# Attention value path: project latent keys to per-head values up front, then multiply the transposed probabilities by them directly

A Trainium2 kernel in Tile, reviewed for correctness before it was run.

## The reference

~~~python
import math
import jax
import jax.numpy as jnp
from jax import lax
import numpy as np
D_MODEL = 1024
BATCH = 1
SEQ = 512
DEPTH = 1
PLE_DIM = 256
N_ATT_HEADS = 8
ATT_HEAD_DIM = 64
ATT_WIDTH = N_ATT_HEADS * ATT_HEAD_DIM
KV_RANK = 128
N_IDX_HEADS = 8
IDX_HEAD_DIM = 64
TOPK_MAX = 256
Q_BLOCK = 128
D_CONV = 512
CONV_GROUPS = 8
CONV_K = 3
D_FF = 2816
FFN_CONV_K = 3
N_BRANCHES = 2
LN_EPS = 1e-5
DEEPNORM_ALPHA = (2.0 * DEPTH) ** 0.25
DEEPNORM_BETA = (8.0 * DEPTH) ** -0.25
IN_SPLITS = (ATT_WIDTH, KV_RANK, N_IDX_HEADS * IDX_HEAD_DIM, IDX_HEAD_DIM, N_IDX_HEADS,
             D_CONV, D_CONV, D_CONV, D_MODEL, D_MODEL)
IN_WIDTH = sum(IN_SPLITS)
kernel_name = "hybrid_dsa_shortconv_convffn_deepnorm_ple"
def _split_points():
    pts, acc = [], 0
    for w in IN_SPLITS[:-1]:
        acc += w
        pts.append(acc)
    return pts
def layer_norm(x, g, b):
    xf = x.astype(jnp.float32)
    mu = jnp.mean(xf, axis=-1, keepdims=True)
    var = jnp.mean(jnp.square(xf - mu), axis=-1, keepdims=True)
    y = (xf - mu) * lax.rsqrt(var + LN_EPS) * g.astype(jnp.float32) + b.astype(jnp.float32)
    return y.astype(x.dtype)
def rms_norm(x, g):
    xf = x.astype(jnp.float32)
    y = xf * lax.rsqrt(jnp.mean(jnp.square(xf), axis=-1, keepdims=True) + LN_EPS) * g.astype(jnp.float32)
    return y.astype(x.dtype)
def causal_dwconv(u, w, b):
    c = u.shape[-1]
    k = w.shape[0]
    out = lax.conv_general_dilated(
        u, w[:, None, :].astype(u.dtype), window_strides=(1,), padding=[(k - 1, 0)],
        dimension_numbers=('NWC', 'WIO', 'NWC'), feature_group_count=c)
    return out + b.astype(u.dtype)
def dsa_sparse_attention(q_lat, c_kv, q_idx, k_idx, w_idx):
    bsz, seq = c_kv.shape[0], c_kv.shape[1]
    topk = min(TOPK_MAX, seq // 4)
    n_blocks = seq // Q_BLOCK
    key_pos = jnp.arange(seq)
    att_scale = ATT_HEAD_DIM ** -0.5
    idx_scale = IDX_HEAD_DIM ** -0.5
    def to_blocks(a):
        return jnp.swapaxes(a.reshape((bsz, n_blocks, Q_BLOCK) + a.shape[2:]), 0, 1)
    def one_block(args):
        blk, qb, qib, wb = args
        q_pos = blk * Q_BLOCK + jnp.arange(Q_BLOCK)
        causal = key_pos[None, :] <= q_pos[:, None]
        raw = jnp.einsum('bqhd,bsd->bqhs', qib, k_idx).astype(jnp.float32) * idx_scale
        score = jnp.einsum('bqhs,bqh->bqs', jax.nn.relu(raw), wb.astype(jnp.float32))
        score = jnp.where(causal[None], score, -jnp.inf)
        _, sel = lax.top_k(score, topk)
        valid = sel <= q_pos[None, :, None]
        c_sel = jax.vmap(lambda c, i: c[i])(c_kv, sel)
        logits = jnp.einsum('bqhr,bqkr->bqhk', qb, c_sel).astype(jnp.float32) * att_scale
        logits = jnp.where(valid[:, :, None, :], logits, -jnp.inf)
        probs = jax.nn.softmax(logits, axis=-1).astype(c_sel.dtype)
        return jnp.einsum('bqhk,bqkr->bqhr', probs, c_sel)
    out = lax.map(one_block, (jnp.arange(n_blocks), to_blocks(q_lat), to_blocks(q_idx), to_blocks(w_idx)))
    return jnp.swapaxes(out, 0, 1).reshape((bsz, seq) + q_lat.shape[2:])
def setup_inputs(seed: int = 0) -> dict:
    key = jax.random.key(seed)
    ks = iter(jax.random.split(key, 40))
    f32 = jnp.float32
    def nrm(shape, scale):
        return jax.random.normal(next(ks), shape, f32) * scale
    def gain(shape):
        return 1.0 + 0.02 * jax.random.normal(next(ks), shape, f32)
    def bias(shape):
        return 0.02 * jax.random.normal(next(ks), shape, f32)
    L = DEPTH
    beta = DEEPNORM_BETA
    return {
        "x": jax.random.normal(next(ks), (BATCH, SEQ, D_MODEL), f32),
        "p": jax.random.normal(next(ks), (DEPTH, BATCH, SEQ, PLE_DIM), f32),
        "ln_emb_g": gain((D_MODEL,)),
        "ln_emb_b": bias((D_MODEL,)),
        "w_in": nrm((L, D_MODEL, IN_WIDTH), D_MODEL ** -0.5),
        "b_gate": bias((L, N_BRANCHES, D_MODEL)),
        "kv_norm_g": gain((L, KV_RANK)),
        "w_uk": nrm((L, N_ATT_HEADS, KV_RANK, ATT_HEAD_DIM), KV_RANK ** -0.5),
        "w_uv": nrm((L, N_ATT_HEADS, KV_RANK, ATT_HEAD_DIM), KV_RANK ** -0.5 * beta),
        "k_idx_ln_g": gain((L, IDX_HEAD_DIM)),
        "k_idx_ln_b": bias((L, IDX_HEAD_DIM)),
        "mix_conv_w": nrm((L, CONV_K, D_CONV), CONV_K ** -0.5),
        "mix_conv_b": bias((L, D_CONV)),
        "w_br_att": nrm((L, ATT_WIDTH, D_MODEL), ATT_WIDTH ** -0.5 * beta),
        "w_br_conv": nrm((L, D_CONV, D_MODEL), D_CONV ** -0.5 * beta),
        "w_o": nrm((L, D_MODEL, D_MODEL), D_MODEL ** -0.5 * beta),
        "ln1_g": gain((L, D_MODEL)),
        "ln1_b": bias((L, D_MODEL)),
        "w_ffn_up": nrm((L, D_MODEL, 2 * D_FF), D_MODEL ** -0.5),
        "ffn_conv_w": nrm((L, FFN_CONV_K, 2 * D_FF), FFN_CONV_K ** -0.5),
        "ffn_conv_b": bias((L, 2 * D_FF)),
        "w_ffn_down": nrm((L, D_FF, D_MODEL), D_FF ** -0.5 * beta),
        "w_ple_gate": nrm((L, D_MODEL, D_MODEL), D_MODEL ** -0.5),
        "b_ple_gate": bias((L, D_MODEL)),
        "w_ple": nrm((L, PLE_DIM, D_MODEL), PLE_DIM ** -0.5 * beta),
        "ln2_g": gain((L, D_MODEL)),
        "ln2_b": bias((L, D_MODEL)),
    }
def reference(x, p, ln_emb_g, ln_emb_b, w_in, b_gate, kv_norm_g, w_uk, w_uv, k_idx_ln_g, k_idx_ln_b,
              mix_conv_w, mix_conv_b, w_br_att, w_br_conv, w_o, ln1_g, ln1_b, w_ffn_up, ffn_conv_w,
              ffn_conv_b, w_ffn_down, w_ple_gate, b_ple_gate, w_ple, ln2_g, ln2_b):
    bsz, seq = x.shape[0], x.shape[1]
    split_points = _split_points()
    h = layer_norm(x, ln_emb_g, ln_emb_b)
    for i in range(DEPTH):
        proj = h @ w_in[i]
        (q_att, c_kv, q_idx, k_idx, w_idx, cv_b, cv_c, cv_x, g_att, g_conv) = jnp.split(proj, split_points, axis=-1)
        q_att = q_att.reshape(bsz, seq, N_ATT_HEADS, ATT_HEAD_DIM)
        c_kv = rms_norm(c_kv, kv_norm_g[i])
        q_lat = jnp.einsum('bshd,hrd->bshr', q_att, w_uk[i])
        q_idx = q_idx.reshape(bsz, seq, N_IDX_HEADS, IDX_HEAD_DIM)
        k_idx = layer_norm(k_idx, k_idx_ln_g[i], k_idx_ln_b[i])
        w_idx = w_idx * (N_IDX_HEADS ** -0.5)
        o_lat = dsa_sparse_attention(q_lat, c_kv, q_idx, k_idx, w_idx)
        att = jnp.einsum('bshr,hrd->bshd', o_lat, w_uv[i]).reshape(bsz, seq, ATT_WIDTH)
        conv_y = cv_b * causal_dwconv(cv_c * cv_x, mix_conv_w[i], mix_conv_b[i])
        merged = (jax.nn.sigmoid(g_att + b_gate[i, 0]) * (att @ w_br_att[i])
                  + jax.nn.sigmoid(g_conv + b_gate[i, 1]) * (conv_y @ w_br_conv[i]))
        h = layer_norm(DEEPNORM_ALPHA * h + merged @ w_o[i], ln1_g[i], ln1_b[i])
        gu = causal_dwconv(h @ w_ffn_up[i], ffn_conv_w[i], ffn_conv_b[i])
        g_ffn, u_ffn = jnp.split(gu, 2, axis=-1)
        ffn = (jax.nn.silu(g_ffn) * u_ffn) @ w_ffn_down[i]
        ple = jax.nn.sigmoid(h @ w_ple_gate[i] + b_ple_gate[i]) * (p[i] @ w_ple[i])
        h = layer_norm(DEEPNORM_ALPHA * h + ffn + ple, ln2_g[i], ln2_b[i])
    return h
_drawn_inputs = setup_inputs
def setup_inputs(seed=0):
    import zlib
    import numpy as np
    out = dict(_drawn_inputs(seed))
    spreads = {}
    factors = {'ln_emb_g': 2.675,
     'ln_emb_b': 2.842,
     'b_gate': 8.0,
     'kv_norm_g': 8.0,
     'w_uk': 3.701,
     'w_uv': 2.835,
     'k_idx_ln_g': 8.0,
     'k_idx_ln_b': 8.0,
     'mix_conv_b': 38.811,
     'w_br_att': 2.845,
     'ln1_g': 2.821,
     'ln1_b': 2.809,
     'ffn_conv_b': 7.129,
     'b_ple_gate': 64.0,
     'ln2_g': 7.835,
     'ln2_b': 7.848}
    for name, (base, spread) in spreads.items():
        noise = np.random.default_rng([zlib.crc32(name.encode()), seed]).standard_normal(out[name].shape)
        drawn = base * np.exp(spread * noise) if base else spread * noise
        out[name] = jnp.asarray(drawn.astype(out[name].dtype))
    for name, factor in factors.items():
        out[name] = (out[name] * factor).astype(out[name].dtype)
    return out
~~~

## The kernel before

This version passed the check below.

Parts that the change does not touch are left out, as marked.

~~~python
from contextlib import ExitStack
import concourse.bass as bass
import concourse.tile as tile
from concourse import mybir
from concourse._compat import with_exitstack
from concourse.masks import make_identity
F32 = mybir.dt.float32
F32R = mybir.dt.float32r
AF = mybir.ActivationFunctionType
OP = mybir.AluOpType
P = 128
S = 512
D = 1024
NB = S // P
KC = D // P
H = 8
R = 128
DFF = 2816
NF = DFF // P
PLE = 256
EPS = 1e-5
ALPHA = 2.0 ** 0.25
TOPK = 128
SCALE = 64 ** -0.5
WSCALE = 8 ** -0.5
NONCAUSAL = -3.0e38
PICKED = -3.4e38
LIMIT = -3.3e38
DROP = -1.0e30
NV_GATE, NV_MW, NV_MB, NV_FW, NV_FB, NV_EG, NV_EB = 0, 16, 28, 32, 164, 208, 216
NV = 224
class Chunk:
    def __init__(self, k, src, resident=False, lo="v", after=0, cols=1024, lead=None, tile_of=None):
        self.k, self.src, self.resident, self.lo_eng, self.after = k, src, resident, lo, after
        self.cols = slice(*cols) if isinstance(cols, tuple) else slice(0, cols)
# ... lines 36 to 40 left out
    def dma(self):
        if self.tile_of is not None:
            return
        self.raw = self.k.wpool.tile([P, 1024], F32, name=f"wr{self.n}", tag="wr", bufs=self.k.RAW)
        self.k.nc.sync.dma_start(self.raw[:, self.cols], self.src[:, self.cols])
    def split(self):
        k, nc = self.k, self.k.nc
        if self.tile_of is not None:
            self.raw = self.tile_of()
        if self.resident == "halves":
            self.parts = [[k.k2(f"w{x}{self.n}{i}", F32R) for x in "hl"] for i in range(2)]
            for i, (hi, lo) in enumerate(self.parts):
                raw = self.raw[:, 512 * i:512 * i + 512]
                nc.scalar.copy(hi, raw)
                k.low(self.lo_eng, lo, raw, hi)
            return
        if self.resident:
            self.hi = k.k4(f"wh{self.n}", F32R)
            self.lo = k.k4(f"wl{self.n}", F32R)
        else:
            self.hi = k.wpool.tile([P, 1024], F32R, name=f"wh{self.n}", tag="wh", bufs=k.WHL)
            self.lo = k.wpool.tile([P, 1024], F32R, name=f"wl{self.n}", tag="wl", bufs=k.WHL)
        hi, lo, raw = (t[:, self.cols] for t in (self.hi, self.lo, self.raw))
        nc.scalar.copy(hi, raw)
        k.low(self.lo_eng, lo, raw, hi)
    def rows(self, i):
        if self.resident == "halves":
            return self.parts[i]
        return [t[:, 512 * i:512 * i + 512] for t in (self.hi, self.lo)]
class Kern:
    RAW = 4
    WHL = 4
    LEAD = 3
    NK4 = 28
    SIDE_NS = 3600
    ATT_AT = (-2, 0, 2, 4, 6, 7, 8, 10, 12, 13, 14)
    def __init__(self, ctx, tc, a, out):
        self.ctx, self.tc, self.nc, self.a, self.out = ctx, tc, tc.nc, a, out
        self._n = 0
        self.wpool = ctx.enter_context(tc.tile_pool(name="wpool", bufs=1))
        self.main = ctx.enter_context(tc.tile_pool(name="main", bufs=1))
        self.small = ctx.enter_context(tc.tile_pool(name="small", bufs=1))
        self.psum = ctx.enter_context(tc.tile_pool(name="psum", bufs=1, space=bass.MemoryType.PSUM))
        self.dram = ctx.enter_context(tc.tile_pool(name="dram", bufs=1, space=bass.MemoryType.DRAM))
        ctx.enter_context(tc.manual_schedule())
    def counter(self):
        self._n += 1
        return self._n
    def k4(self, name, dt=F32, shape=(P, 1024)):
        return self.main.tile(list(shape), dt, name=name, tag="k4", bufs=self.NK4)
    def new_hT(self, name):
        self.hTt = [self.main.tile([P, 4, 2, S], F32R, name=f"{name}{i}", tag="hT", bufs=2) for i in range(2)]
        self.hT = [self.hTt[c // 4][:, c % 4] for c in range(KC)]
    def put_T(self, b, h, blocks):
        nc = self.nc
        tb = slice(b * P, (b + 1) * P)
        for g in range(2):
            t = self.ps("xT")
            for i in range(4):
                c = 4 * g + i
                nc.tensor.transpose(t[:, i * P:(i + 1) * P], h[:, c * P:(c + 1) * P], self.ident)
            hi, lo = (self.hTt[g][:, :, k, tb] for k in range(2))
            if b % 2 == 0:
                blocks[g, b // 2] = self.k4(f"hb{g}{b // 2}", F32, (P, 4, 256))
            x = blocks[g, b // 2][:, :, b % 2 * P:b % 2 * P + P]
            nc.scalar.copy(x, t.rearrange("p (c t) -> p c t", c=4))
            nc.scalar.copy(hi, x)
            nc.vector.tensor_tensor(lo, x, hi.bitcast(F32), op=OP.subtract)
    def k2(self, name, dt=F32, shape=(P, 512)):
        return self.main.tile(list(shape), dt, name=name, tag="k2", bufs=8)
    def ps(self, name):
        return self.psum.tile([P, 512], F32, name=f"{name}_{self.counter()}", tag="ps", bufs=8)
    def sm(self, name, shape, dt=F32, bufs=1):
        return self.small.tile(list(shape), dt, name=f"{name}_{self.counter()}", tag=name, bufs=bufs)
    def low(self, eng, lo, raw, hi):
        (self.nc.vector if eng == "v" else self.nc.gpsimd).tensor_tensor(lo, raw, hi.bitcast(F32), op=OP.subtract)
    def evac_split(self, hi, lo, src):
        self.nc.scalar.copy(hi, src)
        self.nc.vector.tensor_tensor(lo, src, hi.bitcast(F32), op=OP.subtract)
    def evac_split_by_pool(self, name, hi, lo, src):
# ... lines 121 to 123 left out
        self.nc.gpsimd.tensor_tensor(lo, t, hi.bitcast(F32), op=OP.subtract)
    def mm3(self, out, wh, wl, xh, xl, start, stop):
        t = self.nc.tensor
        t.matmul(out, wh, xh, start=start, stop=False)
# ... lines 128 to 169 left out
    def setup(self):
# ... lines 171 to 196 left out
        self.tri = self.k4("tri", F32, (P, S))
        nc.gpsimd.memset(self.tri, 0.0)
        nc.gpsimd.affine_select(self.tri[:, 384:], self.tri[:, 384:], pattern=[[-1, P]],
                                compare_op=OP.is_ge, fill=NONCAUSAL, base=0, channel_multiplier=1)
        self.madd = {0: self.sm("madd0", [P, P])}
        nc.gpsimd.memset(self.madd[0], 0.0)
        nc.gpsimd.affine_select(self.madd[0], self.madd[0], pattern=[[-1, P]],
                                compare_op=OP.is_ge, fill=DROP, base=0, channel_multiplier=1)
        for b in range(1, NB):
            self.madd[b] = self.sm(f"madd{b}", [P, (b + 1) * P])
    def start(self):
        nc, a = self.nc, self.a
        self.new_hT("hT")
        self.hdram = [self.dram.tile([P, D], F32, name=f"hsp{b}", tag=f"hsp{b}") for b in range(NB)]
        self.pwdram = [self.dram.tile([P, D], F32, name=f"psp{i}", tag=f"psp{i}") for i in range(3)]
        pw = [self.k4(f"pws{i}", F32, (P, 2, 512)) for i in range(3)]
        wx = [self.k4(f"wx{i}", F32R, (P, 2, 2, 200)) for i in range(4)]
        self.ckn = self.k4("ckn", F32R, (P, 2, NB, R))
        self.widx = [self.sm("widx", [P, H], bufs=4) for _ in range(NB)]
        rn, cks = {}, {}
        def stats(b, halves=(0, 1)):
            if 0 in halves:
                rn[b] = self.sm("st", [P, 2, 6], bufs=4), self.sm("mv", [P, 2], bufs=4)
            self.ln_stats(self.xb[b], rn[b][0], halves)
        def aggr(b):
            st, mv = rn[b]
            nc.vector.bn_aggr(mv, st)
            rn[b] = mv, self.rstd(mv[:, 1:2])
        def norm(b):
            x, (mv, r) = self.xb[b], rn[b]
            nc.vector.tensor_scalar(x, x, mv[:, 0:1], r, op0=OP.subtract, op1=OP.mult)
        def norm_by_scalar(b):
            mv, r, nmr = self.ln_aggr(rn[b][0])
            nc.scalar.activation(self.xb[b], self.xb[b], AF.Identity, bias=nmr, scale=r)
        def behind(b):
            nc.gpsimd.tensor_tensor(self.sm("behind", [P, 1], bufs=2), self.xb[b][:, :1], self.neghalf, op=OP.mult)
        xT = {}
        def turn(b):
            g = b // 2
            if b % 2 == 0:
                xT[g] = [self.ps("xT") for _ in range(4)]
            for c in range(KC):
                at = c % 2 * 256 + b % 2 * P
                nc.tensor.transpose(xT[g][c // 2][:, at:at + P], self.xb[b][:, c * P:(c + 1) * P], self.ident)
        hx = {}
        def affine(g, q):
# ... lines 243 to 256 left out
        emb = {}
        def ple(b, c, half=0):
            if c == 0:
                emb[half, b] = self.ps("ple")
            nc.tensor.matmul(emb[half, b], self.pT[:, c, b * P:(b + 1) * P], (self.wple, self.wple2)[half][:, c],
                             start=c == 0, stop=c == 1, skip_group_check=True)
        def ple_out(b, half=0):
            nc.scalar.copy(pw[2 * half + b // 2][:, b % 2], emb[half, b])
        def warm(n):
# ... lines 266 to 291 left out
        def small_norm(bs):
            n = len(bs)
            var = self.sm("kvar", [P, 2, n], bufs=2)
            mvs = []
            for i, b in enumerate(bs):
                o = cks[b]
                sq = self.k2(f"sq{b}")[:, :R]
                nc.scalar.activation(sq, o[:, :R], AF.Square, accum_out=var[:, 0, i:i + 1])
                nc.scalar.mul(self.widx[b], o[:, 192:200], WSCALE)
# ... lines 301 to 308 left out
            rf, vf = (t.rearrange("p a b -> p (a b)") for t in (r, var))
            nc.gpsimd.tensor_tensor(rf, vf, self.neghalf.to_broadcast([P, 2 * n]), op=OP.pow)
            def rest():
                for i, b in enumerate(bs):
                    o = cks[b]
                    kn = self.k2(f"kn{b}", F32, (P, 3, 64))
                    nc.vector.scalar_tensor_tensor(kn[:, 2], o[:, R:R + 64], mvs[i][:, 0:1], self.kig,
                                                   op0=OP.subtract, op1=OP.mult)
                    for k in range(2):
                        nc.vector.scalar_tensor_tensor(kn[:, k], kn[:, 2], r[:, 1, i:i + 1], self.kib,
                                                       op0=OP.mult, op1=OP.add)
                    cn = self.sm("cn", [P, R], bufs=4)
                    nc.vector.scalar_tensor_tensor(cn, o[:, :R], r[:, 0, i:i + 1], self.kvg, op0=OP.mult, op1=OP.mult)
                    nc.scalar.copy(self.ckn[:, 0, b], cn)
                    nc.gpsimd.tensor_tensor(self.ckn[:, 1, b], cn, self.ckn[:, 0, b].bitcast(F32), op=OP.subtract)
                    cks[b] = cn, kn
            return rest
        def small_T(b):
            cn, kn = cks[b]
            if b == 0:
                self.ck_ps, self.ki_ps = self.ps("ckT"), self.ps("kiT")
            tb = slice(b * P, (b + 1) * P)
            nc.tensor.transpose(self.ck_ps[:, tb], cn, self.ident)
            nc.tensor.transpose(self.ki_ps[:, tb], kn[:, :2].rearrange("p a d -> p (a d)"), self.ident)
        warm(16)
        for c in range(2):
            for b in range(3):
# ... lines 336 to 348 left out
        behind(1)
        wx_split(0, nc.gpsimd)
        wx_split(1, nc.gpsimd)
        aggr(2)
        wx_split(2, nc.gpsimd)
        wx_split(3, nc.gpsimd)
        for c in range(2):
# ... lines 356 to 410 left out
        self.small_keys = finish
    def fm(self, chunk, n=slice(0, S), nm="fm", o=None):
        o = self.ps(nm)[:, :n.stop - n.start] if o is None else o
        w = [t.rearrange("p (k m) -> p k m", k=KC) for t in (chunk.hi, chunk.lo)]
# ... lines 415 to 418 left out
    def plan(self):
# ... lines 420 to 424 left out
        self.nd = self.ns = 0
        def chunk(src, **kw):
            c = Chunk(self, src, **kw)
            self.chunks.append(c)
            return c
        def step(fn, ws=()):
            i = len(self.steps)
            for w in ws:
# ... lines 433 to 439 left out
        LATE = slice(P, S)
# ... lines 441 to 454 left out
        self.first_half = []
        def in_halves(fn, w):
            ab = [slice(0, 256), slice(256, S)]
            def first():
# ... lines 459 to 466 left out
        def scores(b, heads):
            SB = (b + 1) * P
            if b not in self.score:
                self.score[b] = self.k4(f"score{b}", F32, (P, SB))
            sc = self.score[b]
            os = self.mm3_pair([(self.ps("raw")[:, :SB], self.qiT[h // 2], self.kiT, h % 2) for h in heads],
                               slice((b - 1) * P, b * P), SB)
            for h, o in zip(heads, os):
                rl = self.k2(f"rl{b}_{h}")[:, :SB]
                nc.scalar.activation(rl, o, AF.Relu, scale=SCALE)
                prev = self.tri[:, S - SB:] if h == 0 else sc
                nc.vector.scalar_tensor_tensor(sc, rl, self.widx[b][:, h:h + 1], prev,
                                               op0=OP.mult, op1=OP.add)
        def topk(b):
            SB = (b + 1) * P
            cur = self.score[b]
            tmp = [self.k2(f"tk{b}_{i}")[:, :SB] for i in range(2)]
            for r in range(TOPK // 8):
                m8 = self.sm("m8", [P, 8], bufs=2)
                nc.vector.max(m8, cur)
                nxt = tmp[r % 2]
                nc.vector.match_replace(nxt, m8, cur, PICKED)
                cur = nxt
                yield 2.084 * SB + 395
            nc.vector.tensor_scalar(self.madd[b], cur, LIMIT, DROP, op0=OP.is_ge, op1=OP.mult)
            self.ready.add(b)
            yield SB
        def topks():
            for b in range(1, NB):
                yield from topk(b)
        self.ready = {0}
        self.side = topks()
        self.side_from = None
        self.kT = []
        def uk_prep():
            raw = self.k2("wuk_raw")
            nc.scalar.dma_start(raw, a["w_uk"])
            self.wuk = self.k4("wuk", F32R, (P, 2, 512))
            nc.scalar.copy(self.wuk[:, 0], raw)
            nc.gpsimd.tensor_tensor(self.wuk[:, 1], raw, self.wuk[:, 0].bitcast(F32), op=OP.subtract)
        def kproj():
            for j in range(4):
                o = self.ps("kT")
                js = slice(j * P, (j + 1) * P)
                self.mm3(o, self.wuk[:, 0, js], self.wuk[:, 1, js], self.ckT[:, 0], self.ckT[:, 1], True, True)
                t = self.k4(f"kT{j}", F32R, (P, 2, S))
                self.evac_split(t[:, 0], t[:, 1], o)
                self.kT.append(t)
        self.olat = {}
        self.attT = []
        def att_a(g, b):
            SB = (b + 1) * P
            qs = slice(b * P, (b + 1) * P)
            mx = self.sm("mx", [P, 4], bufs=2)
            sums = self.sm("sums", [P, 4], bufs=2)
            pt = [self.k4(f"p{g}_{b}_{i}", F32, (P, 2, S)) for i in range(2)]
            os = []
            for j in (2 * g, 2 * g + 1):
                os += self.mm3_pair([(self.ps("lg")[:, :SB], self.qaT[j], self.kT[j], i) for i in range(2)], qs, SB)
            for i in range(4):
                l = pt[i // 2][:, i % 2, :SB]
                nc.vector.tensor_tensor_reduce(l, os[i], self.madd[b], 1.0, -3.0e38, OP.add, OP.max,
                                               mx[:, i:i + 1])
            nmx = self.sm("nmx", [P, 4], bufs=2)
            nc.vector.tensor_scalar(nmx, mx, -SCALE, None, op0=OP.mult)
            for i in range(4):
                l = pt[i // 2][:, i % 2, :SB]
                nc.scalar.activation(l, l, AF.Exp, bias=nmx[:, i:i + 1], scale=SCALE,
                                     accum_out=sums[:, i:i + 1])
            rs = self.sm("rs", [P, 4], bufs=2)
            nc.vector.reciprocal(rs, sums)
            for i in range(4):
                l = pt[i // 2][:, i % 2, :SB]
                nc.vector.tensor_scalar(l, l, rs[:, i:i + 1], None, op0=OP.mult)
            return pt
        def att_b(g, b, pt):
            res = []
            for c in range(b + 1):
                t = self.ps("pT")
                for i in range(4):
                    nc.tensor.transpose(t[:, i * P:(i + 1) * P], pt[i // 2][:, i % 2, c * P:(c + 1) * P],
                                        self.ident)
                d = self.k4(f"pT{g}_{b}_{c}", F32R, (P, 2, S))
                self.evac_split(d[:, 0], d[:, 1], t)
                res.append(d)
            return res
        def att_c(g, b, pTs):
            o = self.ps("ol")
            for c, d in enumerate(pTs):
                self.mm3(o, self.ckn[:, 0, c], self.ckn[:, 1, c], d[:, 0], d[:, 1], c == 0, c == b)
            if b == 0:
                self.olat = [[self.k4(f"ol{g}{i}{j}", F32R, (P, 2, S)) for i in range(2)] for j in range(2)]
            tb = slice(b * P, (b + 1) * P)
            o4 = o.rearrange("p (h t) -> p h t", h=4)
            for i in range(2):
                self.evac_split(self.olat[0][i][:, :, tb], self.olat[1][i][:, :, tb], o4[:, 2 * i:2 * i + 2])
        def att_d(g):
            wh, wl = (t.rearrange("p (h d) -> p h d", h=H) for t in (uv.hi, uv.lo))
            for j in range(2 * g, 2 * g + 2):
                o = self.ps("at")
                for i in range(2):
                    h = 2 * j + i
                    xh, xl = (self.olat[k][j % 2][:, i] for k in range(2))
                    self.mm3(o, wh[:, h], wl[:, h], xh, xl, i == 0, i == 1)
                t = self.k4(f"at{j}", F32R, (P, 2, S))
                self.evac_split(t[:, 0], t[:, 1], o)
                self.attT.append(t)
        self.att_state = {}
        seq = [(g, b) for g in range(2) for b in range(NB)]
        def att_step(n):
            def f():
                if n - 3 in (3, 7):
                    att_d((n - 3) // 4)
                if 0 <= n - 2 < len(seq):
                    g, b = seq[n - 2]
                    att_c(g, b, self.att_state.pop(("b", n - 2)))
                if 0 <= n - 1 < len(seq):
                    g, b = seq[n - 1]
                    self.att_state["b", n - 1] = att_b(g, b, self.att_state.pop(("a", n - 1)))
                if 0 <= n < len(seq):
                    g, b = seq[n]
                    while b not in self.ready:
                        next(self.side)
                    self.att_state["a", n] = att_a(g, b)
            return f
        self.cvT = []
        self.cv = {}
        def conv_sb(dst, src, wcol, bcol, tap):
            v = self.vec
            nc.scalar.activation(dst, src, AF.Identity, bias=v[:, bcol:bcol + 1], scale=v[:, wcol + 2 * tap:wcol + 2 * tap + 1])
            nc.vector.scalar_tensor_tensor(dst[:, 1:], src[:, :S - 1], v[:, wcol + tap:wcol + tap + 1], dst[:, 1:],
                                           op0=OP.mult, op1=OP.add)
            nc.vector.scalar_tensor_tensor(dst[:, 2:], src[:, :S - 2], v[:, wcol:wcol + 1], dst[:, 2:],
                                           op0=OP.mult, op1=OP.add)
        def conv_mix(dst, src, j):
            v = self.vec
            w = [v[:, NV_MW + j + 4 * i:NV_MW + j + 4 * i + 1] for i in range(3)]
            nc.scalar.activation(dst, src, AF.Identity, bias=v[:, NV_MB + j:NV_MB + j + 1], scale=w[2])
            for i in (1, 0):
                t = self.k2(f"tap{i}{j}")
                n = S - 2 + i
                nc.scalar.mul(t[:, :n], src[:, :n], w[i])
                nc.gpsimd.tensor_tensor(dst[:, 2 - i:], dst[:, 2 - i:], t[:, :n], op=OP.add)
        def cvc(o, j):
            t = self.k2(f"cvc{j}")
            nc.scalar.copy(t, o)
            self.cv["c"] = t
        def cvx(o, j):
            u = self.k2(f"cvu{j}")
            nc.vector.tensor_tensor(u, o, self.cv["c"], op=OP.mult)
            t = self.k2(f"cvt{j}")
            conv_mix(t, u, j)
            self.cv["t"] = t
# ... lines 620 to 650 left out
        def branch(jj, which, w):
# ... lines 652 to 668 left out
            return f
        def tok_mm(o, w, kk, act, b, start, stop, n=slice(0, 512), check=True):
            tb = slice(b * P, (b + 1) * P)
            wh, wl = (t.rearrange("p (k n) -> p k n", k=2)[:, kk, n] for t in (w.hi, w.lo))
            nc.tensor.matmul(o, act[:, 0, tb], wh, start=start, stop=False, skip_group_check=not check)
            nc.tensor.matmul(o, act[:, 0, tb], wl, start=False, stop=False, skip_group_check=not check)
            nc.tensor.matmul(o, act[:, 1, tb], wh, start=False, stop=stop, skip_group_check=not check)
        def wb(i, **kw):
            return chunk(a["w_b"][i], **kw)
        def and_scores(j, fn):
            def f():
                fn()
                if j < 0:
                    self.small_keys()
# ... lines 683 to 685 left out
            return f
        early = [(wa(8 + i, lo="vp"[i], resident=True), kind) for i, kind in enumerate("cx")]
        for w, kind in early:
            w.second = in_halves(lambda o, kind=kind: fns[kind](o, 0), w)
        for j in range(4):
            fn = qidx(j, w := wa(j))
            step(and_scores(j - 2, fn) if j else fn, [w])
        for i, (w, kind) in enumerate(early):
            step(and_scores(2 + i, w.second), [w])
            w.need = 0
        def with_att(n, fn):
            i = len(self.steps)
            self.own_advance.add(i)
            def f():
                att_step(n)()
                self.advance(i)
                fn()
            return f
        def and_keys(fn):
            def f():
                fn()
                kproj()
            return f
        at_first = len(self.steps)
        order = [("b", 0)] + [("q", j) for j in range(4)] + [(kind, j) for j in range(1, 4) for kind in "cxb"]
        att_at = {len(order) + at: n for n, at in enumerate(self.ATT_AT)}
        order += [("g", 0, 0), ("g", 0, 1), ("g", 1, 0), ("g", 1, 1), ("r", 0, 1),
                  ("g", 2, 0), ("g", 2, 1), ("g", 3, 0), ("g", 3, 1), ("r", 1, 1), ("g", 4, 0), ("g", 4, 1),
                  ("g", 5, 0), ("g", 5, 1), ("r", 2, 1), ("r", 0, 0), ("r", 1, 0), ("r", 2, 0)]
        order += [("g", j, i) for j in (6, 7) for i in range(2)] + [("r", 3, 1), ("r", 3, 0)]
        for i, o in enumerate(order):
            if o[0] == "g":
                w = wa(20 + 2 * o[1] + o[2], lo="p" if i < 16 else "v")
                fn = gate(o[1], o[2], w)
            elif o[0] == "r":
                w = chunk(a["w_br"][2 * o[1] + o[2]], lo="p" if i < 16 else "v")
                fn = branch(o[1], o[2], w)
            elif o[0] == "q":
                w = wa(4 + o[1], lo="v" if o[1] == 1 else "p")
                fn = qatt(o[1], w)
            else:
                w = wa(8 + 3 * o[1] + "cxb".index(o[0]), lo="p" if i else "v")
                fn = conv(*o, w)
            if i == 8:
                fn = and_keys(fn)
            ws = [w]
            n = att_at.get(i)
            if n is not None:
                fn = with_att(n, fn)
            if n == 4:
                uv = chunk(a["w_uv"], resident=True)
                ws.append(uv)
            step(fn, ws)
        uv.last = at_first + max(att_at)
        self.side_from = at_first - 1
        self.h1 = []
        def res_load():
            self.hr = []
            ge, be = self.k4("ge"), self.k4("be")
            self.bcast("ln_emb_g", D, ge)
            self.bcast("ln_emb_b", D, be)
            for t in (ge, be):
                nc.scalar.mul(t, t, ALPHA)
            for b in range(NB):
                t = self.k4(f"hr{b}")
                nc.sync.dma_start(t, self.hdram[b])
# ... lines 752 to 757 left out
        def ln1_load():
            self.g1, self.b1 = self.k4("g1"), self.k4("b1")
            self.bcast("ln1_g", D, self.g1)
            self.bcast("ln1_b", D, self.b1)
        self.preps.setdefault(at_first + max(att_at) + 2, []).append(res_load)
        for b in range(NB):
            self.preps.setdefault(at_first + max(att_at) + 4 + b, []).append(lambda b=b: res_affine(b))
        self.zps = {}
        def onto(h, b):
            self.zps[h, b] = self.ps("wo")
            nc.scalar.copy(self.zps[h, b], self.hr[b][:, 512 * h:512 * h + 512])
        self.preps.setdefault(len(self.steps) - 1, []).append(lambda: [onto(0, b) for b in range(NB)])
        def wo_half0(kk, w):
# ... lines 771 to 793 left out
        def ln1_T(b):
            if b == 0:
                self.new_hT("h1T")
            self.put_T(b, self.h1[b], self.hblock)
        def wo_half1(b, ws):
            def f():
                if b < NB - 1:
# ... lines 801 to 853 left out
        GATE = {"a": ("X", 0, 0), "b": ("Y", 1, 0), "cd": ("Z", None, 0), "acd": ("X", None, 2),
# ... lines 855 to 927 left out
        HALF = NF // 2
# ... lines 929 to 982 left out
        BY_BLOCKS = list(range(1, 20))
        EARLY = 15
        wsum = {j: [self.dram.tile([P, 1024], F32, name=f"ws{i}{j}", tag=f"ws{i}{j}") for i in range(2)]
# ... lines 986 to 1011 left out
        def row_parts(n):
# ... lines 1013 to 1018 left out
            return f
        def block_mm(o, w, at, rows, start, stop):
            wh, wl = (t.rearrange("p (k m) -> p k m", k=KC)[:, 4 * at:4 * at + 4] for t in (w.hi, w.lo))
            for c, (xh, xl) in enumerate(rows):
# ... lines 1023 to 1026 left out
        def by_blocks(j, n, w):
# ... lines 1028 to 1030 left out
            def f():
# ... lines 1032 to 1034 left out
                A, B = slice(0, 256), slice(256, 512)
# ... lines 1036 to 1059 left out
        NCH = 6
        wd = a["w_dn"]
        sd = {n: [self.dram.tile([P, 1024], F32, name=f"sd{n}{i}", tag=f"sd{n}{i}") for i in range(NCH)]
# ... lines 1063 to 1067 left out
        def sum_copy(n, i):
            return lambda: nc.sync.dma_start(sd[n][i], wd[base[n], i])
        def sum_add(n, i, cols=slice(0, 1024)):
            return lambda: nc.gpsimd.dma_start(sd[n][i][:, cols], adds[n](i)[:, cols], accum_op=OP.add,
                                               max_dma_last_dim=4096)
# ... lines 1073 to 1107 left out
        for q in range(3):
            self.preps.setdefault(at_ff + n_ff - (4, 2, 0)[q], []).append(lambda q=q: last_sums(q))
        def at_step(at, f, eng=None):
            def g():
                if eng is not None:
# ... lines 1113 to 1139 left out
        TAILC = 4
        PRODUCTS = ((wd[0], "B11", "X"), (wd[1], "B21", "Y"), (sd["acd"], "T2", "X"), (wd[3], "T4", "W"),
# ... lines 1142 to 1144 left out
        def take_part(name, q):
            n = 4 if q < 2 else HALF - 8
            if name in ("B21", "T1"):
                if q == 0:
                    t = [self.main.tile([P, 4, 2, S], F32R, name=f"{name}{x}", tag="hT", bufs=2) for x in "hl"]
# ... lines 1150 to 1241 left out
        def last_norm(b):
# ... lines 1243 to 1270 left out
            else:
                rest()
        def tail(blk, ws):
            b = 2 + blk
            def f():
                for at, (o, c) in enumerate(zip(self.banks["V"][blk], cuts(6, blk))):
                    for kk in range(0 if at else NCH - TAILC, NCH):
                        product_mm(o, slice(*c), 6, kk, ws[kk], blk)
                    if at:
                        nc.vector.bn_stats(self.st2[b][:, at], o)
                    else:
                        add_to(b, slice(*c), o)
                        part_stats(b, slice(*c))
                    if self.pending:
                        self.pending.pop()()
                last_norm(b)
            return f
        self.pending = []
        for i, (name, q) in enumerate((p[1], q) for p in PRODUCTS[1:] for q in range(3)):
            self.preps.setdefault(len(self.steps) + 8 * i // 5, []).append(lambda x=name, q=q: take_part(x, q))
        ws = []
        for n, (src, name, bank) in enumerate(PRODUCTS):
            for kk in range(NCH if n < 6 else NCH - TAILC):
                w = chunk(src[kk], resident=n == 6, cols=1024 if kk < NCH - 1 else 512)
                step(product(n, kk, w), [w])
                if n == 6:
                    ws.append(w)
        ws += [chunk(sd["abcd"][kk], resident=kk > 3, cols=1024 if kk < NCH - 1 else 512) for kk in range(NCH - TAILC, NCH)]
        for blk in range(2):
            step(tail(blk, ws), ws if blk else ws[NCH - TAILC:])
        self.preps.setdefault(5, []).append(uk_prep)
        nxt = 10 ** 9
        for c in reversed(self.chunks):
            c.due = max(min(c.need - c.lead, nxt - 1 if c.last > c.need else nxt), c.after)
            nxt = c.due
    def advance(self, i, most=10 ** 9):
        ch = self.chunks
        def load():
            while self.nd < len(ch) and self.nd < self.ns + self.RAW:
                ch[self.nd].dma()
                self.nd += 1
        load()
        while self.ns < min(len(ch), most) and ch[self.ns].due <= i:
            c = ch[self.ns]
            if not c.resident and sum(not x.resident and x.last >= i for x in ch[:self.ns]) >= self.WHL:
                break
            c.split()
            self.ns += 1
            load()
    def run(self):
        for i, fn in enumerate(self.steps):
            if i not in self.own_advance:
                self.advance(i)
            for f in self.preps.get(i, ()):
                f()
            fn()
            if self.side_from is not None and i >= self.side_from:
                left = self.SIDE_NS
                while left > 0:
# ... lines 1330 to 1337 left out
def _layout(inputs):
    import numpy as np
    g = {k: np.asarray(v) for k, v in inputs.items()}
    w_in = g["w_in"][0]
    at = np.cumsum([0, 512, 128, 512, 64, 8, 512, 512, 512, 1024, 1024])
    q_att, c_kv, q_idx, k_idx, w_idx, cv_b, cv_c, cv_x, g_att, g_conv = (
        w_in[:, at[i]:at[i + 1]] for i in range(10))
    def rows(w):
        return w.reshape(w.shape[0] // P, P, w.shape[1]).transpose(1, 0, 2)
    def col(w, j):
        return rows(w[:, j * P:(j + 1) * P]).reshape(P, -1)
    up = g["w_ffn_up"][0]
    wa = [col(q_idx, j) for j in range(4)] + [col(q_att, j) for j in range(4)]
# ... lines 1351 to 1356 left out
    def halves(w):
        r = rows(w)
        return [r[:, 2 * kk:2 * kk + 2, h * 512:(h + 1) * 512].reshape(P, -1)
                for h in range(2) for kk in range(r.shape[1] // 2)]
    wb = (halves(g["w_o"][0]) + halves(g["w_ple"][0]) + halves(g["w_ple_gate"][0]))
    down = np.zeros((4, 6, P, 1024), np.float32)
    for q in range(4):
        k, n = q % 2, q // 2
        r = rows(g["w_ffn_down"][0][k * (DFF // 2):(k + 1) * (DFF // 2), n * 512:(n + 1) * 512])
        for i in range(6):
            t = r[:, 2 * i:2 * i + 2].reshape(P, -1)
            down[q, i, :, :t.shape[1]] = t
    br = [np.concatenate([col(w, 2 * jj), col(w, 2 * jj + 1)], axis=1)
          for jj in range(4) for w in (g["w_br_att"][0], g["w_br_conv"][0])]
    uv = np.zeros((P, H, 2, 64), np.float32)
    for h in range(H):
        uv[:, h, h % 2] = g["w_uv"][0, h]
    vecs = np.zeros((P, NV), np.float32)
    vecs[:, NV_GATE:NV_GATE + 16] = g["b_gate"][0].reshape(16, P).T
    vecs[:, NV_MW:NV_MW + 12] = g["mix_conv_w"][0].reshape(12, P).T
    vecs[:, NV_MB:NV_MB + 4] = g["mix_conv_b"][0].reshape(4, P).T
    vecs[:, NV_FW:NV_FW + 132] = g["ffn_conv_w"][0].reshape(132, P).T
    vecs[:, NV_FB:NV_FB + 44] = g["ffn_conv_b"][0].reshape(44, P).T
    vecs[:, NV_EG:NV_EG + 8] = g["ln_emb_g"].reshape(8, P).T
    vecs[:, NV_EB:NV_EB + 8] = g["ln_emb_b"].reshape(8, P).T
    return {
        "x": g["x"][0], "p_T": rows(np.ascontiguousarray(g["p"][0, 0].T)).reshape(P, -1),
        "w_a": np.stack(wa), "w_b": np.stack(wb), "w_br": np.stack(br), "w_dn": down,
        "w_x": rows(np.concatenate([c_kv, k_idx, w_idx], axis=1)).reshape(P, -1),
        "w_uk": g["w_uk"][0].transpose(1, 0, 2).reshape(P, -1),
        "w_uv": uv.reshape(P, -1),
        "vecs": vecs,
        "ln_emb_g": g["ln_emb_g"], "ln_emb_b": g["ln_emb_b"],
        "ln1_g": g["ln1_g"][0], "ln1_b": g["ln1_b"][0],
        "ln2_g": g["ln2_g"][0], "ln2_b": g["ln2_b"][0],
        "kv_norm_g": g["kv_norm_g"][0], "k_idx_ln_g": g["k_idx_ln_g"][0], "k_idx_ln_b": g["k_idx_ln_b"][0],
        "b_ple_gate": g["b_ple_gate"][0],
    }
def kernel(**inputs):
    import numpy as np
    import concourse.bacc as bacc
    from concourse.bass_utils import run_bass_kernel_spmd
    nc = bacc.Bacc("TRN2", target_bir_lowering=False, num_devices=1,
                   dynamic_dma_scratch_size=2048)
    arrays, args = {}, {}
    for name, v in _layout(inputs).items():
        v = np.ascontiguousarray(v)
        arrays[f"in_{name}"] = v
        args[name] = nc.dram_tensor(f"in_{name}", v.shape, mybir.dt.from_np(v.dtype), kind="ExternalInput").ap()
    out = nc.dram_tensor("out", (S, D), F32, kind="ExternalOutput").ap()
    with tile.TileContext(nc) as tc:
        tile_decoder_layer(tc, args, out)
    r = run_bass_kernel_spmd(nc, [arrays], core_ids=[0])
    return np.asarray(r.results[0]["out"]).reshape(1, S, D)
~~~

## The change

The value projection moves ahead of the attention sum. `vproj` multiplies the latent keys `ckT` by `w_uv` once to give per-token values for all eight heads, and `att_c` multiplies these by the transposed probabilities with plain fp32 matmuls. The two heads of a pair go to partitions 0–63 and 64–127 of one bank. This drops the second latent copy `ckn`, the `olat` tiles, the zero-padded `w_uv` and the high/low split of the probabilities. The attention pipeline shrinks from eleven steps to ten.

~~~diff
--- before.py
+++ after.py
@@ -72,9 +72,9 @@
     WHL = 4
     LEAD = 3
     NK4 = 28
     SIDE_NS = 3600
-    ATT_AT = (-2, 0, 2, 4, 6, 7, 8, 10, 12, 13, 14)
+    ATT_AT = (-2, 0, 2, 4, 6, 8, 9, 10, 12, 14)
     def __init__(self, ctx, tc, a, out):
         self.ctx, self.tc, self.nc, self.a, self.out = ctx, tc, tc.nc, a, out
         self._n = 0
         self.wpool = ctx.enter_context(tc.tile_pool(name="wpool", bufs=1))
@@ -210,9 +210,8 @@
         self.hdram = [self.dram.tile([P, D], F32, name=f"hsp{b}", tag=f"hsp{b}") for b in range(NB)]
         self.pwdram = [self.dram.tile([P, D], F32, name=f"psp{i}", tag=f"psp{i}") for i in range(3)]
         pw = [self.k4(f"pws{i}", F32, (P, 2, 512)) for i in range(3)]
         wx = [self.k4(f"wx{i}", F32R, (P, 2, 2, 200)) for i in range(4)]
-        self.ckn = self.k4("ckn", F32R, (P, 2, NB, R))
         self.widx = [self.sm("widx", [P, H], bufs=4) for _ in range(NB)]
         rn, cks = {}, {}
         def stats(b, halves=(0, 1)):
             if 0 in halves:
@@ -318,10 +317,8 @@
                         nc.vector.scalar_tensor_tensor(kn[:, k], kn[:, 2], r[:, 1, i:i + 1], self.kib,
                                                        op0=OP.mult, op1=OP.add)
                     cn = self.sm("cn", [P, R], bufs=4)
                     nc.vector.scalar_tensor_tensor(cn, o[:, :R], r[:, 0, i:i + 1], self.kvg, op0=OP.mult, op1=OP.mult)
-                    nc.scalar.copy(self.ckn[:, 0, b], cn)
-                    nc.gpsimd.tensor_tensor(self.ckn[:, 1, b], cn, self.ckn[:, 0, b].bitcast(F32), op=OP.subtract)
                     cks[b] = cn, kn
             return rest
         def small_T(b):
             cn, kn = cks[b]
@@ -497,23 +494,37 @@
         self.ready = {0}
         self.side = topks()
         self.side_from = None
         self.kT = []
-        def uk_prep():
-            raw = self.k2("wuk_raw")
-            nc.scalar.dma_start(raw, a["w_uk"])
-            self.wuk = self.k4("wuk", F32R, (P, 2, 512))
-            nc.scalar.copy(self.wuk[:, 0], raw)
-            nc.gpsimd.tensor_tensor(self.wuk[:, 1], raw, self.wuk[:, 0].bitcast(F32), op=OP.subtract)
+        self.latent_w = {}
+        def latent_prep(name):
+            def f():
+                raw = self.k2(f"{name}_raw")
+                nc.scalar.dma_start(raw, a[name])
+                w = self.latent_w[name] = self.k4(name, F32R, (P, 2, 512))
+                nc.scalar.copy(w[:, 0], raw)
+                nc.gpsimd.tensor_tensor(w[:, 1], raw, w[:, 0].bitcast(F32), op=OP.subtract)
+            return f
         def kproj():
+            wuk = self.latent_w["w_uk"]
             for j in range(4):
                 o = self.ps("kT")
                 js = slice(j * P, (j + 1) * P)
-                self.mm3(o, self.wuk[:, 0, js], self.wuk[:, 1, js], self.ckT[:, 0], self.ckT[:, 1], True, True)
+                self.mm3(o, wuk[:, 0, js], wuk[:, 1, js], self.ckT[:, 0], self.ckT[:, 1], True, True)
                 t = self.k4(f"kT{j}", F32R, (P, 2, S))
                 self.evac_split(t[:, 0], t[:, 1], o)
                 self.kT.append(t)
-        self.olat = {}
+        self.vals = []
+        def vproj():
+            w = self.latent_w["w_uv"]
+            for c in range(NB):
+                o = self.ps("vl")
+                cs = slice(c * P, (c + 1) * P)
+                self.mm3(o, self.ckT[:, 0, cs], self.ckT[:, 1, cs], w[:, 0], w[:, 1], True, True)
+                if c % 2 == 0:
+                    t = self.k4(f"vl{c}", F32, (P, 2, S))
+                nc.scalar.copy(t[:, c % 2], o)
+                self.vals.append(t[:, c % 2])
         self.attT = []
         def att_a(g, b):
             SB = (b + 1) * P
             qs = slice(b * P, (b + 1) * P)
@@ -539,56 +550,50 @@
                 l = pt[i // 2][:, i % 2, :SB]
                 nc.vector.tensor_scalar(l, l, rs[:, i:i + 1], None, op0=OP.mult)
             return pt
         def att_b(g, b, pt):
-            res = []
+            pv = self.pv.setdefault(g, {})
             for c in range(b + 1):
                 t = self.ps("pT")
                 for i in range(4):
                     nc.tensor.transpose(t[:, i * P:(i + 1) * P], pt[i // 2][:, i % 2, c * P:(c + 1) * P],
                                         self.ident)
-                d = self.k4(f"pT{g}_{b}_{c}", F32R, (P, 2, S))
-                self.evac_split(d[:, 0], d[:, 1], t)
-                res.append(d)
-            return res
-        def att_c(g, b, pTs):
-            o = self.ps("ol")
-            for c, d in enumerate(pTs):
-                self.mm3(o, self.ckn[:, 0, c], self.ckn[:, 1, c], d[:, 0], d[:, 1], c == 0, c == b)
-            if b == 0:
-                self.olat = [[self.k4(f"ol{g}{i}{j}", F32R, (P, 2, S)) for i in range(2)] for j in range(2)]
-            tb = slice(b * P, (b + 1) * P)
-            o4 = o.rearrange("p (h t) -> p h t", h=4)
-            for i in range(2):
-                self.evac_split(self.olat[0][i][:, :, tb], self.olat[1][i][:, :, tb], o4[:, 2 * i:2 * i + 2])
-        def att_d(g):
-            wh, wl = (t.rearrange("p (h d) -> p h d", h=H) for t in (uv.hi, uv.lo))
+                if c == b and b % 2:
+                    pv[c, b // 2] = self.k2(f"pT{g}_{b}_{c}", F32, (P, 4, P))
+                elif (c, b // 2) not in pv:
+                    pv[c, b // 2] = self.k4(f"pT{g}_{b}_{c}", F32, (P, 4, 2 * P))
+                at = slice(0, P) if c == b else slice(b % 2 * P, b % 2 * P + P)
+                nc.scalar.copy(pv[c, b // 2][:, :, at], t.rearrange("p (h t) -> p h t", h=4))
+        def att_c(g):
             for j in range(2 * g, 2 * g + 2):
                 o = self.ps("at")
-                for i in range(2):
-                    h = 2 * j + i
-                    xh, xl = (self.olat[k][j % 2][:, i] for k in range(2))
-                    self.mm3(o, wh[:, h], wl[:, h], xh, xl, i == 0, i == 1)
+                for half in range(2):
+                    for c in range(2 * half + 2):
+                        for i in range(2):
+                            x = self.pv[g][c, half][:, 2 * j - 4 * g + i]
+                            n = x.shape[-1]
+                            h = 2 * j + i
+                            nc.tensor.matmul(o[64 * i:64 * i + 64, 256 * half + 256 - n:256 * half + 256],
+                                             self.vals[c][:, 64 * h:64 * h + 64], x,
+                                             start=c == 0, stop=c == 2 * half + 1, skip_group_check=True)
                 t = self.k4(f"at{j}", F32R, (P, 2, S))
                 self.evac_split(t[:, 0], t[:, 1], o)
                 self.attT.append(t)
-        self.att_state = {}
+            del self.pv[g]
+        self.att_state, self.pv = {}, {}
         seq = [(g, b) for g in range(2) for b in range(NB)]
         def att_step(n):
             def f():
-                if n - 3 in (3, 7):
-                    att_d((n - 3) // 4)
-                if 0 <= n - 2 < len(seq):
-                    g, b = seq[n - 2]
-                    att_c(g, b, self.att_state.pop(("b", n - 2)))
+                if n in (5, 9):
+                    att_c(n // 9)
                 if 0 <= n - 1 < len(seq):
                     g, b = seq[n - 1]
-                    self.att_state["b", n - 1] = att_b(g, b, self.att_state.pop(("a", n - 1)))
+                    att_b(g, b, self.att_state.pop(n - 1))
                 if 0 <= n < len(seq):
                     g, b = seq[n]
                     while b not in self.ready:
                         next(self.side)
-                    self.att_state["a", n] = att_a(g, b)
+                    self.att_state[n] = att_a(g, b)
             return f
         self.cvT = []
         self.cv = {}
         def conv_sb(dst, src, wcol, bcol, tap):
@@ -700,12 +705,12 @@
                 att_step(n)()
                 self.advance(i)
                 fn()
             return f
-        def and_keys(fn):
+        def and_latent(fn, proj):
             def f():
                 fn()
-                kproj()
+                proj()
             return f
         at_first = len(self.steps)
         order = [("b", 0)] + [("q", j) for j in range(4)] + [(kind, j) for j in range(1, 4) for kind in "cxb"]
         att_at = {len(order) + at: n for n, at in enumerate(self.ATT_AT)}
@@ -725,19 +730,14 @@
                 fn = qatt(o[1], w)
             else:
                 w = wa(8 + 3 * o[1] + "cxb".index(o[0]), lo="p" if i else "v")
                 fn = conv(*o, w)
-            if i == 8:
-                fn = and_keys(fn)
-            ws = [w]
+            if i in (8, 10):
+                fn = and_latent(fn, kproj if i == 8 else vproj)
             n = att_at.get(i)
             if n is not None:
                 fn = with_att(n, fn)
-            if n == 4:
-                uv = chunk(a["w_uv"], resident=True)
-                ws.append(uv)
-            step(fn, ws)
-        uv.last = at_first + max(att_at)
+            step(fn, [w])
         self.side_from = at_first - 1
         self.h1 = []
         def res_load():
             self.hr = []
@@ -1297,9 +1297,10 @@
                     ws.append(w)
         ws += [chunk(sd["abcd"][kk], resident=kk > 3, cols=1024 if kk < NCH - 1 else 512) for kk in range(NCH - TAILC, NCH)]
         for blk in range(2):
             step(tail(blk, ws), ws if blk else ws[NCH - TAILC:])
-        self.preps.setdefault(5, []).append(uk_prep)
+        for n, name in ((5, "w_uk"), (8, "w_uv")):
+            self.preps.setdefault(n, []).append(latent_prep(name))
         nxt = 10 ** 9
         for c in reversed(self.chunks):
             c.due = max(min(c.need - c.lead, nxt - 1 if c.last > c.need else nxt), c.after)
             nxt = c.due
@@ -1367,11 +1368,8 @@
             t = r[:, 2 * i:2 * i + 2].reshape(P, -1)
             down[q, i, :, :t.shape[1]] = t
     br = [np.concatenate([col(w, 2 * jj), col(w, 2 * jj + 1)], axis=1)
           for jj in range(4) for w in (g["w_br_att"][0], g["w_br_conv"][0])]
-    uv = np.zeros((P, H, 2, 64), np.float32)
-    for h in range(H):
-        uv[:, h, h % 2] = g["w_uv"][0, h]
     vecs = np.zeros((P, NV), np.float32)
     vecs[:, NV_GATE:NV_GATE + 16] = g["b_gate"][0].reshape(16, P).T
     vecs[:, NV_MW:NV_MW + 12] = g["mix_conv_w"][0].reshape(12, P).T
     vecs[:, NV_MB:NV_MB + 4] = g["mix_conv_b"][0].reshape(4, P).T
@@ -1383,9 +1381,9 @@
         "x": g["x"][0], "p_T": rows(np.ascontiguousarray(g["p"][0, 0].T)).reshape(P, -1),
         "w_a": np.stack(wa), "w_b": np.stack(wb), "w_br": np.stack(br), "w_dn": down,
         "w_x": rows(np.concatenate([c_kv, k_idx, w_idx], axis=1)).reshape(P, -1),
         "w_uk": g["w_uk"][0].transpose(1, 0, 2).reshape(P, -1),
-        "w_uv": uv.reshape(P, -1),
+        "w_uv": g["w_uv"][0].transpose(1, 0, 2).reshape(P, -1),
         "vecs": vecs,
         "ln_emb_g": g["ln_emb_g"], "ln_emb_b": g["ln_emb_b"],
         "ln1_g": g["ln1_g"][0], "ln1_b": g["ln1_b"][0],
         "ln2_g": g["ln2_g"][0], "ln2_b": g["ln2_b"][0],
~~~

## The check

The check is the build for the chip, then a run in the instruction-level simulator with its race detector on. The run must end, and the outputs must be finite and agree with the reference within bounds. The ways it can end:

A. it passes
B. a data race: two accesses to the same memory (SBUF, PSUM or DRAM) that nothing orders, a PSUM bank conflict among them
C. a semaphore race: a wait that different increments can meet, or an increment or clear that is not ordered with a wait and can change what the wait sees
D. deadlock or hang: instructions wait on each other for ever, whether the build finds the cycle, the simulator stops, or the run times out
E. NaN or inf turns up in an output or on the way
F. wrong values: finite, but they differ from the reference by more than the check allows
G. a read of memory that was never written or still holds another tile's data, or an access out of bounds
H. the build refuses the kernel: no space, an operand or instruction that the hardware rules do not allow, or a check of the builder such as low-precision accumulation
I. the chip stops the program with an error

## The review, before the run

**Block bookkeeping in `pv`.** `att_b` keys tiles by `(c, b // 2)`.
- Tile (0,0) gets columns 0:128 at b=0 and 128:256 at b=1.
- Tiles (0,1), (1,1) and (2,1) get 0:128 at b=2 and 128:256 at b=3. For c=b=2, `at` is `slice(0, P)`.
- The odd diagonals (1,0) and (3,1) are 128 wide, in `k2`.
- Every byte that `att_c` reads is written. The output slice `256 * half + 256 - n` gives 128:256 and 384:512 for the narrow tiles, which are the columns of queries b=1 and b=3.

**Head indices.** `2 * j - 4 * g + i` runs over 0..3, in the order `att_a` fills `os`. `w_uv` is now laid out `[r, h*64+d]`, so `64 * h` picks head h in `vals`. Output partition `64*i+d` matches the old padded layout that the branch weights expect.

**PSUM accumulation.** This place deserves the least trust. In one bank, heads i=0 and i=1 interleave, each with `start=c == 0`, and half 1 starts after half 0.
- The Trainium skill (PSUM — Partial Sum Buffer) says a start clears bits only over the bank and the written quadrants. The two heads occupy different quadrant pairs, so neither clears the other.
- Half 1's start clears the bits of half 0 but not its data, and half 0 has already had its last matmul.
- At c=0 the moving operand is 256 wide, so every later narrower matmul adds onto set bits.

**Column placement.** The output at partition 64 has M=64 and plain F32 operands on both sides. The old code padded `w_uv` with zeros so that its F32R matmuls wrote all 128 partitions. The skill (TensorE: Matmul & The Clock Gate) allows column tiles that start at 64. It names no fp32 exception, but a builder rule for fp32 here cannot be ruled out from the page.

**Ordering.** `vproj` runs after order index 10 (step 16). `latent_prep("w_uv")` runs at step 8, and `ckT` is finished in an early scores step. `att_c(n // 9)` gives group 0 at n=5 and group 1 at n=9; `att_b` for (0,3) runs at n=4 and for (1,3) at n=8. `attT` is complete at index 28, and the first attention branch is at index 29. Cross-engine order comes from Tile dependencies.

**`k4` slots (28).**
- At index 10: `ckT`, `w_uv`, two `vl`, four `kT`, four `qaT`, three conv outputs and about two scores make about 17.
- At index 22: two `vl`, four `pv`, two `pt`, two `at`, two `qaT`, two `kT`, four conv outputs and about five gate tiles make about 23.
- The old version held `ckn`, two `uv`, four `olat` and up to four `d` tiles there, so the peak falls. The extra life of `ckT` falls where the pool is slack. Gate tiles lie in omitted code and are estimated.

**`k2` slots (8).** At most two `pT` tiles live across steps, from index 16 on, after the last conv step. Two `tk` tiles can coexist until top-k ends by n=3. Branch temporaries have room. `w_uv_raw` is short-lived.

**PSUM slots.** `vproj` and `att_c` use a bank each time and evacuate it in program order. None is held across steps.

**Old names.** In the visible code nothing still reads `ckn`, `olat`, `uv` or `self.wuk`. `uv.last` went with its chunk, so the chunk schedule stays consistent.

**Dtypes.** `vproj` multiplies F32R high/low parts that were written as F32R; `att_c` uses F32 on both sides. `w_uv` arrives as [128, 512], matching `raw`.

**Numerics.** Probabilities are already normalised before transposing. The reassociation `P·(C·W)` is exact algebra, and fp32 products lose nothing against the three-product split. Top-k selection is untouched. Masked entries are still driven to zero by `madd`.

Chances: A 0.82, B 0.02, C 0.01, D 0.04, E 0.01, F 0.03, G 0.02, H 0.04, I 0.01.

Forecast: A

## The result

The version passed the check. It also gave the right result on a Trainium2 chip.

## Which parts matter

Each of these was run through the same check:

- the change without its part at lines 76 to 214 (from `ATT_AT = (-2, 0, 2, 4, 6, 7, 8, 10, 12, 13, 14)`) of the kernel before: passed the check

## Why

The riskiest place is the accumulation in `att_c`. Two heads and two query halves share one bank, and every matmul carries `skip_group_check=True`.

The heads write `o[64 * i:64 * i + 64, ...]`, so they sit in different 32-partition quadrants. One head's `start=c == 0` cannot clear the other's written bits.

The halves do share quadrants. They are safe because `for half in range(2)` is outside the loop over `c`, so half 0 has finished adding before half 1's start clears the bits. That start leaves half 0's data in place. With the two loops swapped, half 1's start would fall between half 0's c=0 and c=1. The c=1 matmul would then overwrite columns 128:256 instead of adding to them, giving finite wrong values for query block 1 (not run).

The second place is the mixed tile widths. For each group, `att_b` fills four 256-wide tiles, (0,0), (0,1), (1,1) and (2,1), by one even and one odd query block. It also makes two 128-wide tiles, (1,0) and (3,1), through `if c == b and b % 2:`. The causal mask leaves those two no even block. `256 * half + 256 - n` places them at columns 128:256 and 384:512, which belong to query blocks 1 and 3. A 256-wide tile for an odd diagonal, with `at` as written, would be filled in its first half and leave its second half unwritten; the matmul over all 256 columns would then read memory that was never written or still holds another tile's data (not run).

The third place is code order.
- The w_uv preparation runs at step 8. `vproj` hangs on order index 10; with the six printed steps before the list, that is step 16.
- The first attention entry is at index 14 - 2 = 12, so the values exist before any attention step.
- `att_step(4)` makes block 3 of group 0, and `att_step(5)` starts with `att_c(0)`. `att_step(8)` and `att_step(9)` do the same for group 1.
- With the new `ATT_AT`, `att_c(1)` falls at index 14 + 14 = 28, one before `("r", 0, 0)` at index 29. `att_step(n)()` also runs ahead of the step's own function.
- Had the test read `n in (4, 8)`, `att_c` would run before that step's `att_b` and look up a missing key (3, 1) while the kernel is traced (not run).

The new layout `g["w_uv"][0].transpose(1, 0, 2)` gives rank rows and columns h*64+d, which `self.vals[c][:, 64 * h:64 * h + 64]` expects. A group's heads are 4g to 4g+3, so `2 * j - 4 * g + i` runs from 0 to 3.

The run with the part at lines 76 to 214 left out also passed. It keeps the eleven-entry `ATT_AT` and the `ckn` declaration. `att_step(10)` then does nothing, and `att_c` runs at indices 21 and 27. So the rest of the change depends on neither the new spacing nor the removed declaration.

The runs do not show how many of the 28 `k4` slots are in use at the peak, since the gate and branch code is partly left out. They show only that the schedule could be built both ways. They also do not measure how far plain fp32 products differ from the old three-product split; they show only that the outputs stay within bounds.

## On a chip

A simulator pass leaves open whether silicon's written bits, which the Trainium skill (PSUM — Partial Sum Buffer) describes as one per quadrant and column, treat the interleaved heads and halves the same way, since a mistake there raises no error on the chip. Here the chip run gave the right result, so that question is answered for this kernel and its inputs. Nothing shown covers repeated runs.

## The review in hindsight

The forecast was right. The deciding step was the PSUM paragraph: it separated the two heads by quadrant, then noted that half 1's start clears "the bits of half 0 but not its data" and that half 0 "has already had its last matmul". It also saw that c=0 is 256 wide, so the narrower matmuls add onto set bits. Together with the list of which tile gets which columns, this closed the accumulation and unwritten-read cases in `att_c` by code lines.

The doubt about F32 operands at partition 64 was fairly marked as not settled by the page; the build accepted them and the chip gave right values.

One weak spot remains. The `k4` total of about 23 rests partly on estimated gate tiles, as the review says; the total of about 17 has no gate tiles in it but rests on an estimate of two score tiles. The firmer argument was the comparison with the old version, in which `ckn`, the `uv` pair, the four `olat` tiles and the per-block `d` tiles disappear. The pass is consistent with that, but does not confirm the counts.

## What to carry to other kernels

When several accumulation groups share a PSUM bank, list every start in issue order. Check that no group in the same quadrants still has an add to come when a later start clears the bits; a start leaves finished data in place outside the columns it writes. When tiles of different widths replace uniform ones, write out which trip fills which columns and which output columns each width reaches. When a pipeline loses a stage, recount at which step each producer runs and compare it with the first consumer.
